# A change to a kernel

A Trainium2 kernel in Tile. Each change is traced through the code before it is run; then its result is given, and at the end why.

## The inputs

From the reference program:

~~~python
D_MODEL = 1024
BATCH = 1
SEQ = 256
DEPTH = 1
GRID_W = 64
HEAD_DIM = 64
NA_HEADS = 8
NA_WIN_H = 8
NA_WIN_W = 16
GQA_HEADS = 8
GQA_KV_HEADS = 2
Q_BLOCK = 128
ROPE_THETA = 10000.0
PEER_HEADS = 8
PEER_NKEYS = 128
PEER_EXPERTS = PEER_NKEYS * PEER_NKEYS
PEER_QDIM = 256
PEER_HALF = PEER_QDIM // 2
PEER_TOPK = 16
PEER_CHUNK = 128
EPS = 1e-6
NA_WIDTH = NA_HEADS * HEAD_DIM
GQA_Q_WIDTH = GQA_HEADS * HEAD_DIM
GQA_KV_WIDTH = GQA_KV_HEADS * HEAD_DIM
IN_SPLITS = (NA_WIDTH, NA_WIDTH, NA_WIDTH, GQA_Q_WIDTH, GQA_KV_WIDTH, GQA_KV_WIDTH, D_MODEL, D_MODEL)
IN_WIDTH = sum(IN_SPLITS)
IN_SPLIT_POINTS = tuple(int(p) for p in np.cumsum(IN_SPLITS)[:-1])
GDN_HEADS = 4
GDN_DK = 128
GDN_DV = 128
HG_HEADS = 4
HG_DK = 128
HG_DV = 128
GDN_QK = GDN_HEADS * GDN_DK
GDN_V = GDN_HEADS * GDN_DV
HG_K = HG_HEADS * HG_DK
HG_V = HG_HEADS * HG_DV
D_MIX = GDN_V + HG_V
D_IN = 2 * GDN_QK + 2 * GDN_V + 2 * GDN_HEADS + 2 * HG_K + 2 * HG_V
CONV_K = 4
CHUNK = 64
N_EXPERTS = 64
def setup_inputs(seed=0):
    out = dict(first_inputs(seed))
    for name, value in second_inputs(seed + 1).items():
        if name != "x":
            out[name + "_2"] = value
    return out
def setup_inputs(seed=0):
    import zlib
    import numpy as np
    out = dict(_drawn_inputs(seed))
    spreads = {}
    factors = {'norm1_w_2': 3.744,
     'gdn_norm_w_2': 34.458,
     'hg_lb_2': 8.0,
     'hg_norm_w_2': 28.356,
     'final_norm_w_2': 8.798,
     'norm2_w_2': 8.0,
     'router_bias_2': 7.302}
    for name, (base, spread) in spreads.items():
        noise = np.random.default_rng([zlib.crc32(name.encode()), seed]).standard_normal(out[name].shape)
        drawn = base * np.exp(spread * noise) if base else spread * noise
        out[name] = jnp.asarray(drawn.astype(out[name].dtype))
    for name, factor in factors.items():
        out[name] = (out[name] * factor).astype(out[name].dtype)
    return out
~~~

## The kernel

This version passes the check below. Parts that the changes do not touch are left out, as marked.

~~~python
from contextlib import ExitStack
from functools import partial
from itertools import chain
import numpy as np
import concourse.bass as bass
import concourse.tile as tile
from concourse import mybir
from concourse._compat import with_exitstack
F32 = mybir.dt.float32
F32R = mybir.dt.float32r
BF = mybir.dt.bfloat16
U32 = mybir.dt.uint32
AF = mybir.ActivationFunctionType
OP = mybir.AluOpType
AX = mybir.AxisListType
PSUM = bass.MemoryType.PSUM
P = 128
T = 256
D = 1024
NC8 = 8
# ... lines 21 to 24 left out
def setup(tc, ctx):
    e = Env()
    e.tc, e.nc, e.ctx = tc, tc.nc, ctx
    e.const = ctx.enter_context(tc.tile_pool(name="const", bufs=1))
    e.stage = ctx.enter_context(tc.tile_pool(name="stage", bufs=1))
    e.ps = ctx.enter_context(tc.tile_pool(name="ps", bufs=1, space=PSUM))
    e.res = ctx.enter_context(tc.tile_pool(name="res", bufs=1))
    e.n = 0
    e.raw_bufs, e.w_bufs, e.mm_bufs, e.att_bufs, e.tr_bufs, e.overflow = 4, 2, 4, 2, 2, True
    e.scr = ("nscr", 1)
    nc = e.nc
    e.ident = e.const.tile([P, P], F32, name="ident")
# ... lines 37 to 43 left out
def uid(e, s):
    e.n += 1
    return f"{s}_{e.n}"
# ... lines 47 to 50 left out
def split(e, hi, lo, src, eng=None):
    e.nc.scalar.activation(hi, src, AF.Copy)
    (eng or e.nc.vector).tensor_sub(lo, src, hi.bitcast(F32))
# ... lines 54 to 66 left out
    (eng or e.nc.scalar).dma_start(t, bass.AP(tensor=src.tensor, offset=src.offset + off, ap=[[0, P], [1, n]]))
    return t
def rstd(e, pool, ss, n, inv, name, act=False):
# ... lines 70 to 72 left out
        nc.scalar.activation(s, ss, AF.Sqrt, bias=e.eps, scale=inv)
        nc.vector.reciprocal(y, s)
        return y
    nc.vector.tensor_scalar(s, ss, inv, EPS, op0=OP.mult, op1=OP.add)
# ... lines 77 to 88 left out
    e.nc.scalar.activation(e.junk, after, func, bias=e.eps, scale=0.0)
def transposed(e, h, tt, dst_hi, dst_lo, nch=NC8, c0=0):
# ... lines 91 to 100 left out
def norm_rows(e, pool, x, g, out):
    nc = e.nc
    ss = pool.tile([P, 1], F32, tag="nss", name=uid(e, "nss"), bufs=2)
    scr = pool.tile([P, D], F32, tag=e.scr[0], name=uid(e, "nscr"), bufs=e.scr[1])
    nc.scalar.activation(scr, x, AF.Square, accum_out=ss)
    r = rstd(e, pool, ss, 1, 1.0 / D, "nr", True)
    nc.vector.scalar_tensor_tensor(out, x, r, g, op0=OP.mult, op1=OP.mult)
def block1_mix(e, a, x, begin):
    nc, tc = e.nc, e.tc
    ctx, cin = ExitStack(), ExitStack()
    keep = ctx.enter_context(tc.tile_pool(name="b1k", bufs=1))
    pool = cin.enter_context(tc.tile_pool(name="b1", bufs=1))
    wk = cin.enter_context(tc.tile_pool(name="b1w", bufs=2))
    ps = e.ps
# ... lines 115 to 121 left out
    hT = [keep.tile([P, NC8, T], F32R, tag=f"hT{i}", name=f"hT{i}") for i in range(2)]
    for tt in range(2):
# ... lines 124 to 128 left out
    def stationary(blk, out, eng=None):
# ... lines 130 to 134 left out
        p = ps.tile([P, 512], F32, tag="mm", name=uid(e, "pqk"), bufs=e.mm_bufs)
# ... lines 136 to 138 left out
        pt = [ps.tile([P, 512], F32, tag="mm", name=uid(e, "pmv"), bufs=e.mm_bufs) for _ in range(2)]
# ... lines 140 to 152 left out
    def attention(pair, q_of, k_of, v_of, bias_of, dst):
        PT = []
        for j in range(2):
# ... lines 156 to 159 left out
            S = wk.tile([P, 2, T], F32, tag="S", name=uid(e, "S"), bufs=2)
            mx = wk.tile([P, 2], F32, tag="mx", name=uid(e, "mx"), bufs=3)
            sm = wk.tile([P, 2], F32, tag="sm", name=uid(e, "sm"), bufs=3)
            if bias_of is not None:
# ... lines 164 to 168 left out
                src, sc = S, 1.0
            else:
                nc.vector.tensor_reduce(mx, pS, axis=AX.X, op=OP.max, negate=True)
                nc.vector.tensor_scalar(mx, mx, 0.125, None, op0=OP.mult)
                src, sc = pS, 0.125
            for i in range(2):
                nc.scalar.activation(S[:, i], src[:, i], AF.Exp, bias=mx[:, i:i + 1], scale=sc,
                                     accum_out=sm[:, i:i + 1])
# ... lines 177 to 205 left out
    for tt, p in enumerate(moving(range(0, 4), 512, 2)):
# ... lines 207 to 211 left out
    ss = wk.tile([P, 2, 10], F32, tag="ss", name="ss", bufs=1)
    qks = []
    for tt in range(2):
# ... lines 215 to 224 left out
    for tt, qk in enumerate(qks):
# ... lines 226 to 254 left out
    def gate(b):
        p = ps.tile([P, 512], F32, tag="mm", name=uid(e, "pg"), bufs=e.mm_bufs)
# ... lines 257 to 279 left out
    wk = ctx.enter_context(tc.tile_pool(name="b1o", bufs=2))
# ... lines 281 to 286 left out
            p = ps.tile([P, 2, T], F32, tag="mm", name=uid(e, "pp"), bufs=e.mm_bufs)
# ... lines 288 to 305 left out
    for nh in range(2):
        pt = [ps.tile([P, 512], F32, tag="mm", name=uid(e, "po"), bufs=e.mm_bufs) for _ in range(2)]
# ... lines 308 to 314 left out
        for tt in range(2):
            if nh == 1:
                out_chunks(pt, w, range(4), tt)
            xs = x[tt][:, nh * 512:(nh + 1) * 512]
# ... lines 319 to 366 left out
def peer_norm(e, a, x, s):
# ... lines 368 to 371 left out
    wk = wx.enter_context(e.tc.tile_pool(name="pn", bufs=1, side="right"))
    g = row(e, wk, a["norm2_g"], D, "g2", eng=nc.sync)
    ss = [wk.tile([P, 2], F32, name=f"pss{t}") for t in range(2)]
    def done(t, nh):
        half = [slice(k * 512, (k + 1) * 512) for k in range(2)]
# ... lines 377 to 388 left out
def peer(e, a, x, away, s, side, after, finish):
    nc = e.nc
    ps = e.ps
# ... lines 392 to 409 left out
    sc = [rp.tile([P, 16, P], F32, name=f"scores{t}") for t in range(2)]
# ... lines 411 to 414 left out
        p = ps.tile([P, 512], F32, tag="mm", name=uid(e, "pq"), bufs=e.mm_bufs)
# ... lines 416 to 423 left out
        for tt in range(2):
# ... lines 425 to 427 left out
    sk, last = None, None
    for b in range(16):
# ... lines 430 to 432 left out
        last = now
    last()
    slot = [rq.tile([P, T], F16, name=f"slot{k}") for k in range(4)]
# ... lines 436 to 447 left out
        for tt in range(2):
# ... lines 449 to 492 left out
            be = rp.tile([P, 8, 16], F32, tag="be", name=uid(e, "be"))
# ... lines 494 to 577 left out
    acc = [[ps.tile([P, 512], F32, tag="mm", name=f"acc{t}{n}", bufs=e.mm_bufs) for n in range(2)] for t in range(2)]
# ... lines 579 to 586 left out
    def mm_out(j, w, h, tt, ns=range(2)):
# ... lines 588 to 594 left out
        for tt in range(2):
# ... lines 596 to 621 left out
    held = [(j, *load_out(j, partial(load_in, w), (extra[2 * i:2 * i + 2] if i < 2 else None)))
            for i, (j, w) in enumerate(zip(order[-TAIL:], room))]
# ... lines 624 to 641 left out
def modulation(e, a, pools, load):
    nc = e.nc
    mod = []
    for i, (pool, n) in enumerate(zip(pools, (2, 4))):
        o = len(mod) * D
        acc = pool.tile([P, n * D], F32, name=f"ada{i}")
# ... lines 648 to 706 left out
def mixer_start(e, a, x, m, tail, load_w):
# ... lines 708 to 713 left out
    ss = [pool.tile([P, 6], F32, tag="mss", name=f"mss{t}", bufs=2) for t in range(2)]
    half = [slice(k * 512, (k + 1) * 512) for k in range(2)]
# ... lines 716 to 723 left out
    def norm(t, eng, between=None):
# ... lines 725 to 741 left out
    def turn(t):
        for k, s in enumerate(half):
            transposed(e, h[t][:, s], t, *m.hT, nch=4, c0=4 * k)
    pf = [None, None]
    def project(t, blks=range(4)):
        if 0 in blks:
            pf[t] = e.ps.tile([P, 512], F32, tag="mm", name=uid(e, "pmv"), bufs=e.mm_bufs)
        for i in blks:
            wh, wl = (v.rearrange("p (c n) -> p c n", c=2) for v in ws[i])
            for k in range(2):
                c, s = 2 * i + k, slice(t * P, (t + 1) * P)
                mm3(e, pf[t], m.hT[0][:, c, s], m.hT[1][:, c, s], wh[:, k], wl[:, k], c == 0, c == NC8 - 1)
# ... lines 754 to 758 left out
    turn(0)
    ws.append(load(3))
    project(0, range(3))
    r.append(norm(1, nc.vector))
    turn(1)
# ... lines 764 to 767 left out
    def fetch():
        if m.todo:
            nm, b = m.todo.pop(0)
            m.ready[nm, b] = m.load(a[nm][b], eng=slow(nm, b))
# ... lines 772 to 782 left out
def mixer(e, a, x, m):
    nc = e.nc
    ps = e.ps
    slow = m.slow
    hT, mod, al, dtb, lb, lc = m.hT, m.mod, m.al, m.dtb, m.lb, m.lc
    ctx = ExitStack()
    pool = ctx.enter_context(e.tc.tile_pool(name="mix", bufs=1))
    wk = ctx.enter_context(e.tc.tile_pool(name="mixw", bufs=2))
# ... lines 791 to 803 left out
    def weights(nm, b, c):
        return [w.rearrange("p (c n) -> p c n", c=c) for w in m.ready.pop((nm, b), None) or m.load(a[nm][b], eng=slow(nm, b))]
    def stationary(blk, name):
        p = ps.tile([P, 512], F32, tag="mm", name=uid(e, name), bufs=e.mm_bufs)
        wh, wl = weights("w2a", blk, NC8)
        for c in range(NC8):
            mm3(e, p[:, :T], wh[:, c], wl[:, c], hT[0][:, c], hT[1][:, c], c == 0, c == NC8 - 1)
        return p[:, :T]
    def moving(blks, src, lhs, name="pmv", per=4):
        pt = [ps.tile([P, 512], F32, tag="mm", name=uid(e, name), bufs=e.mm_bufs) for _ in range(2)]
        for i0 in range(0, 4, per):
            w = [weights(src, b, 2) for b in blks[i0:i0 + per]]
            for tt in range(2):
                s = slice(tt * P, (tt + 1) * P)
                for i, (wh, wl) in enumerate(w):
                    for k in range(2):
                        c = 2 * (i0 + i) + k
                        mm3(e, pt[tt], lhs[0][:, c, s], lhs[1][:, c, s], wh[:, k], wl[:, k], c == 0, c == NC8 - 1)
# ... lines 822 to 828 left out
    def conv(i, hd):
# ... lines 830 to 832 left out
        nc.scalar.activation(y, p, AF.Copy, scale=w[:, 3:4])
        m.fetch()
        for j in range(3):
            d = 3 - j
            nc.vector.scalar_tensor_tensor(y[:, d:], p[:, :T - d], w[:, j:j + 1], y[:, d:], op0=OP.mult, op1=OP.add)
        return partial(conv_end, i, hd, y)
    def conv_end(i, hd, y):
        if i == 2:
            m.mark = nc.scalar.activation(y, y, AF.Silu)
            pv = ps.tile([P, 2, P], F32, tag="tr", name=uid(e, "pv"), bufs=e.tr_bufs)
            for b in range(2):
                nc.tensor.transpose(pv[:, b], y[:, b * P:(b + 1) * P], e.ident)
# ... lines 845 to 849 left out
        nc.scalar.activation(sq, qk[i][:, hd], AF.Square)
# ... lines 851 to 881 left out
    for tt in range(2):
        nc.tensor.transpose(pt[:, tt], ba[:, tt * P:(tt + 1) * P], e.ident[:8, :8])
    nc.scalar.activation(beta, pt[:, :, 0:4], AF.Sigmoid)
    nc.vector.tensor_tensor(z, pt[:, :, 4:8], dtb[:, None, :].to_broadcast([P, 2, 4]), op=OP.add)
# ... lines 886 to 889 left out
    nc.vector.scalar_tensor_tensor(gl, z, -1.0, al[:, None, :].to_broadcast([P, 2, 4]), op0=OP.mult, op1=OP.mult)
    for lf in lfs:
        nc.scalar.activation(lf, lf, AF.Ln)
    for tt, kk in enumerate(kks):
        pk = ps.tile([P, 4, P], F32, tag="tr", name=uid(e, "pkb"), bufs=e.tr_bufs)
        for hd in range(4):
            nc.tensor.transpose(pk[:, hd], kk[:, hd * P:(hd + 1) * P], e.ident)
        nc.vector.tensor_copy(kB[:, :, tt * P:(tt + 1) * P], pk)
    ends.append(conv(1, 1))
    ends.pop(0)()
    for tt, lf in enumerate(lfs):
# ... lines 901 to 903 left out
        nc.scalar.activation(bl[:, :, tt * P:(tt + 1) * P], pb, AF.Copy)
    for hd in (2, 3):
        ends.append(conv(1, hd))
# ... lines 907 to 909 left out
    nc.vector.scalar_tensor_tensor(nk, ssq[1], EPS, rk, op0=OP.add, op1=OP.mult)
# ... lines 911 to 926 left out
    idb = e.ident[:, None, :].to_broadcast([P, 4, P])
    def delta():
# ... lines 929 to 936 left out
        for hd in range(4):
            pg = ps.tile([P, 2, T], F32, tag="att", name=uid(e, "pg"), bufs=e.att_bufs)
            for b in range(2):
                g1 = gl[:, b, hd:hd + 1].to_broadcast([P, P])
                s = slice(b * P, (b + 1) * P)
                nc.tensor.matmul(pg[:, 0, s], g1, tri, start=True, stop=True)
                nc.tensor.matmul(pg[:, 1, s], g1, cross, start=True, stop=b == 0)
                if b:
                    nc.tensor.matmul(pg[:, 1, s], gl[:, 0, hd:hd + 1].to_broadcast([P, P]), ones,
                                     start=False, stop=True)
            dec = []
            for b in range(2):
                s = slice(b * P, T)
                n = T - b * P
                X = wk.tile([P, T], F32, tag="X", name=uid(e, "X"), bufs=2)
                nc.vector.scalar_tensor_tensor(X[:, :n], pg[:, 1, s], gcol[:, 1, b, hd:hd + 1], cmask[:, :n],
                                               op0=OP.subtract, op1=OP.add)
                nc.vector.scalar_tensor_tensor(X[:, :n], pg[:, 0, s], gcol[:, 0, b, hd:hd + 1], X[:, :n],
                                               op0=OP.subtract, op1=OP.add)
                nc.scalar.activation(X[:, :n], X[:, :n], AF.Exp)
                dec.append(X)
            for b in range(2):
                s = slice(b * P, T)
# ... lines 960 to 973 left out
        for b in range(2):
            pl = ps.tile([P, 4, P], F32, tag="tr", name=uid(e, "pl"), bufs=e.tr_bufs)
            for hd in range(4):
                nc.tensor.transpose(pl[:, hd], N[b][:, hd], e.ident)
            L = pool.tile([P, 4, P], F32, name=f"L{b}")
            nc.scalar.activation(L, pl, AF.Copy)
            Lt.append(L)
            R.append(pool.tile([P, 4, P], F32, name=f"R{b}"))
            Tm.append(pool.tile([P, 4, P], F32, name=f"Tm{b}"))
            for dst, src, lv in ((R[b], N[b], lvl), (Tm[b], L, lvt)):
                nc.vector.tensor_tensor(dst, src, lv[:, 0:1].to_broadcast([P, 4, P]), op=OP.mult)
                nc.vector.tensor_tensor(dst, idb, dst, op=OP.subtract)
            yield
        for k in range(1, 7):
            for b in range(2):
                Lm = wk.tile([P, 4, P], F32, tag="mid", name=uid(e, "Lm"), bufs=4)
                nc.vector.tensor_tensor(Lm, Lt[b], lvt[:, k:k + 1].to_broadcast([P, 4, P]), op=OP.mult)
                py = ps.tile([P, 4, P], F32, tag="att", name=uid(e, "py"), bufs=e.att_bufs)
                for hd in range(4):
                    nc.tensor.matmul(py[:, hd], Lm[:, hd], R[b][:, hd], start=True, stop=True)
                Y = wk.tile([P, 4, P], F32, tag="mid", name=uid(e, "Y"), bufs=4)
                nc.scalar.activation(Y, py, AF.Copy)
# ... lines 996 to 999 left out
                if k < 6:
                    pt = ps.tile([P, 4, P], F32, tag="tr", name=uid(e, "pt"), bufs=e.tr_bufs)
                    for hd in range(4):
                        nc.tensor.transpose(pt[:, hd], R[b][:, hd], e.ident)
                    nc.scalar.activation(Tm[b], pt, AF.Copy)
            yield
        for b in range(2):
# ... lines 1007 to 1014 left out
            nc.scalar.activation(W[b], pw, AF.Copy)
            yield
    AT = [pool.tile([P, 4, P], F32, name=f"AT{b}") for b in range(3)]
    last = []
    def hgrn():
        for b in range(2):
            nc.gpsimd.memset(AT[b], 0.0)
            pd = ps.tile([P, 4, P], F32, tag="att", name=uid(e, "pd"), bufs=e.att_bufs)
            for hd in range(4):
                s = slice(b * P, (b + 1) * P)
# ... lines 1025 to 1027 left out
        for k in range(8):
            h = 1 << k
            X = wk.tile([P, 4, T], F32, tag="HX", name=uid(e, "HX"), bufs=1)
            Z = wk.tile([P, 4, T], F32, tag="HZ", name=uid(e, "HZ"), bufs=2)
            if h <= 64:
                n = 1024 // (2 * h)
                b3 = flat(bl).rearrange("p (n f j) -> p n f j", f=2, j=h)
                x3 = flat(X).rearrange("p (n f j) -> p n f j", f=2, j=h)
                anc = b3[:, :, 0, h - 1:h].to_broadcast([P, n, h])
# ... lines 1037 to 1041 left out
            else:
                tot = [bl[:, :, 64 * i + 63:64 * i + 64].to_broadcast([P, 4, 64]) for i in range(4)]
                c = [slice(64 * i, 64 * i + 64) for i in range(4)]
                nc.vector.tensor_tensor(X[:, :, c[0]], tot[0], bl[:, :, c[0]], op=OP.subtract)
                nc.vector.tensor_tensor(X[:, :, c[0]], X[:, :, c[0]], tot[1], op=OP.add)
                nc.vector.tensor_tensor(X[:, :, c[1]], tot[1], bl[:, :, c[1]], op=OP.subtract)
                nc.vector.tensor_copy(X[:, :, c[2]], bl[:, :, c[2]])
                nc.vector.tensor_tensor(X[:, :, c[3]], bl[:, :, c[3]], tot[2], op=OP.add)
            nc.scalar.activation(X, X, AF.Exp)
            last[:] = [X]
            z3, x3, k3, q3 = (flat(t).rearrange("p (n f j) -> p n f j", f=2, j=h) for t in (Z, X, kB, qB))
            nc.vector.tensor_tensor(z3[:, :, 0], x3[:, :, 0], k3[:, :, 0], op=OP.mult)
            nc.vector.tensor_tensor(z3[:, :, 1], x3[:, :, 1], q3[:, :, 1], op=OP.mult)
            if h <= 64:
                for b in range(2):
                    s = slice(b * P, (b + 1) * P)
# ... lines 1058 to 1060 left out
                    nc.vector.copy_predicated(AT[b], lvl[:, k:k + 1].to_broadcast([P, 4, P]).bitcast(U32), pz)
            else:
# ... lines 1063 to 1065 left out
                nc.scalar.activation(AT[2], pz, AF.Copy)
# ... lines 1067 to 1069 left out
    def gates():
        for s in range(2):
            for tt, p in enumerate(moving(range(8 + 4 * s, 12 + 4 * s), "w2b", hT)):
                nc.scalar.activation(g[s][tt], p, AF.Copy)
            yield
        iB.append(pool.tile([P, 2, 512], F32, tag="qk0", name="iB"))
        for tt, p in enumerate(moving(range(4, 8), "w2b", hT)):
            nc.scalar.activation(iB[0][:, tt], p, AF.Copy)
# ... lines 1078 to 1080 left out
    with e.tc.issue_after(m.mark.ins):
        while chains:
            for i, (c, rate) in enumerate(chains):
# ... lines 1084 to 1092 left out
    for tt in range(2):
# ... lines 1094 to 1096 left out
        nc.vector.tensor_tensor(gA[tt], gA[tt], gnw[:, None, :].to_broadcast([P, 4, P]), op=OP.mult)
# ... lines 1098 to 1100 left out
    warm(e, AF.Sqrt, last[0][:, 0, 0:1])
    po = []
    for tt, tag in enumerate(("att", "mm")):
        pa, pb = (ps.tile([P, 4, P], F32, tag=tag, name=uid(e, "po"), bufs=e.att_bufs if tag == "att" else e.mm_bufs)
# ... lines 1105 to 1111 left out
        for hd in range(4):
            s = slice(hd * P, (hd + 1) * P)
# ... lines 1114 to 1118 left out
        po.append((pa, pb))
    ss = []
    def stats(tt):
# ... lines 1122 to 1124 left out
        nc.scalar.activation(sq, pa, AF.Square)
        nc.vector.tensor_reduce(sa, sq, axis=AX.X, op=OP.add)
        nc.vector.tensor_mul(sa, sa, rq[:, tt])
        nc.vector.tensor_mul(sa, sa, rq[:, tt])
        nc.scalar.activation(sq, pb, AF.Square, accum_out=sb)
        ra, rb = rstd(e, wk, sa, 4, 1.0 / P, "ro", True), rstd(e, wk, sb, 1, 1.0 / 512, "rb", True)
        nc.vector.tensor_mul(ra, ra, rq[:, tt])
        ss.append((ra, rb))
    o = [m.pool.tile([P, D], F32, tag="mh", name=uid(e, "o"), bufs=2) for _ in range(2)]
    def out_a(tt):
        for hd in range(4):
            nc.vector.scalar_tensor_tensor(o[tt][:, hd * P:(hd + 1) * P], po[tt][0][:, hd], ss[tt][0][:, hd:hd + 1],
                                           gA[tt][:, hd], op0=OP.mult, op1=OP.mult)
    def out_b(tt):
        nc.vector.scalar_tensor_tensor(o[tt][:, 512:], po[tt][1].rearrange("p a b -> p (a b)"), ss[tt][1], gB[tt],
# ... lines 1140 to 1142 left out
    t0 = turned(e, o[0], 0, 0, *hT)
    out_b(0)
    t1 = turned(e, o[0], 4, 0, *hT)
# ... lines 1146 to 1148 left out
    m.po = [ps.tile([P, 512], F32, tag="mm", name=uid(e, "po"), bufs=e.mm_bufs) for _ in range(2)]
# ... lines 1150 to 1153 left out
    t0, t1 = turned(e, o[1], 0, 1, *hT), turned(e, o[1], 4, 1, *hT)
# ... lines 1155 to 1159 left out
def turned(e, h, q, tt, dst_hi, dst_lo):
    p = e.ps.tile([P, 4, P], F32, tag="tr", name=uid(e, "ptr"), bufs=e.tr_bufs)
    for k in range(4):
        e.nc.tensor.transpose(p[:, k], h[:, (q + k) * P:(q + k + 1) * P], e.ident)
    dh, dl = (d[:, q:q + 4, tt * P:(tt + 1) * P] for d in (dst_hi, dst_lo))
    e.nc.scalar.activation(dh, p, AF.Copy)
    return lambda: e.nc.vector.tensor_sub(dl, p, dh.bitcast(F32))
def out_block(e, m, tt, i):
    wh, wl = (w.rearrange("p (c n) -> p c n", c=2) for w in m.w[i])
    s = slice(tt * P, (tt + 1) * P)
    for k in range(2):
        c = 2 * i + k
        mm3(e, m.po[tt], m.hT[0][:, c, s], m.hT[1][:, c, s], wh[:, k], wl[:, k], c == 0, c == NC8 - 1)
# ... lines 1173 to 1206 left out
NE = 64
STATIC = 3
# ... lines 1209 to 1216 left out
def wide_load(e, raw, parts):
    raw, parts = ([q[:2] for q in r for _ in range(q[-1])] for r in (raw, parts))
    raw = [(*q, "raw") for q in raw]
    def load(src, whole=False, eng=None):
        raw.append(raw.pop(0))
        pool, bufs, tag = raw[-1]
# ... lines 1223 to 1226 left out
        parts.append(parts.pop(0))
        pool, bufs = parts[-1]
        hi, lo = (pool.tile([P, 1024], F32R, tag=g, name=uid(e, g), bufs=bufs) for g in ("whi", "wlo"))
        split(e, hi, lo, t, eng)
# ... lines 1231 to 1233 left out
def shared(*ranks, base=0):
    out, lo = [], 0
    for r, n in ranks:
        out.append((r, lo, lo + n, base))
        lo += n
    return out
def columns(unit):
    n = next(n for n in (P, 64, 32) if not any((hi - lo) % n for _, lo, hi, _ in unit))
    return [(slice(t, t + n), i) for i, (_, lo, hi, _) in enumerate(unit) for t in range(lo, hi, n)]
def mixture():
# ... lines 1244 to 1249 left out
    at = ([0.15, 0.33, 0.84], None, None, [0.0, 0.3, 0.8])
    order = sorted((at[k][j] if at[k] else (j + 0.5) / len(us), k, u) for k, us in enumerate(kinds) for j, u in enumerate(us))
    return [u for _, _, u in order]
def blocks_of(units):
    order = []
    for u in range(len(units) + 1):
        for (which, n, v) in ((0, 4, u), (1, 2, u - 1)):
            if 0 <= v < len(units):
                order += [(which, k, q[0]) for k in range(n) for q in units[v]]
    return order
def moe(e, a, x, m, late, out):
    nc, tc, ps = e.nc, e.tc, e.ps
    ctx = ExitStack()
    early = ctx.enter_context(tc.tile_pool(name="moe0", bufs=1))
    wk = ctx.enter_context(tc.tile_pool(name="moew", bufs=2))
    mod = m.mod
    load = wide_load(e, [(early, RAW0), (e.stage, e.raw_bufs)], [])
    def add_to(t, p, n, g):
        s = slice(n * 512, (n + 1) * 512)
        v = wk.tile([P, 512], F32, tag="t5", name=uid(e, "t5"))
        nc.vector.tensor_mul(v, p, g[:, s])
        nc.vector.tensor_add(x[t][:, s], x[t][:, s], v)
    h = [wk.tile([P, D], F32, tag=t, name=uid(e, "eh"), bufs=1) for t in ("yh", "yl")]
    ssn = wk.tile([P, 2, 3], F32, tag="ssn", name="ssn", bufs=1)
    wb = []
    def square(tt, n):
        s = slice(n * 512, (n + 1) * 512)
        nc.scalar.activation(h[tt][:, s], x[tt][:, s], AF.Square, accum_out=ssn[:, tt, n:n + 1])
    def normed(tt, r, n):
        s = slice(n * 512, (n + 1) * 512)
        nc.vector.scalar_tensor_tensor(h[tt][:, s], x[tt][:, s], r, mod[4][:, s], op0=OP.mult, op1=OP.mult)
        nc.vector.tensor_add(h[tt][:, s], h[tt][:, s], mod[3][:, s])
# ... lines 1282 to 1284 left out
    add_to(0, m.po[0], 0, mod[2])
    square(0, 0)
    wg = [load(a["ws_gu"][b], True) for b in range(2)]
    for i in range(4):
        out_block(e, m, 1, i)
        wb.append(m.load(a["w_out_2"][4 + i]))
    po = m.po
    m.w, m.po = wb, [ps.tile([P, 512], F32, tag="mm", name=uid(e, "po"), bufs=e.mm_bufs) for _ in range(2)]
    for i in range(4):
        out_block(e, m, 0, i)
    add_to(1, po[1], 0, mod[2])
    wg.append(load(a["ws_gu"][2], True))
    wr = load(a["w_router"], True)
    square(1, 0)
    add_to(0, m.po[0], 1, mod[2])
# ... lines 1300 to 1304 left out
    hs = [pool.tile([P, 2, D], F32R, name=f"hs{i}") for i in range(2)]
    hT = pool.tile([P, NC8, T], F32, tag="ehT", name="ehT")
# ... lines 1307 to 1310 left out
    def turn_in(tt, n):
        p = ps.tile([P, 4, P], F32, tag="tr", name=uid(e, "ptr"), bufs=e.tr_bufs)
        for k in range(4):
            nc.tensor.transpose(p[:, k], h[tt][:, (4 * n + k) * P:(4 * n + k + 1) * P], e.ident)
        nc.scalar.activation(hT[:, 4 * n:4 * n + 4, tt * P:(tt + 1) * P], p, AF.Copy)
    for n in range(2):
        turn_in(0, n)
    add_to(1, m.po[1], 1, mod[2])
# ... lines 1319 to 1329 left out
    bias = row(e, pool, a["router_bias"], NE, "rb", eng=nc.gpsimd)
    def gu_block(pg, x, b, w):
        for k in range(2):
            c = 2 * b + k
            nc.tensor.matmul(pg, x[:, c], w[:, k * 512:(k + 1) * 512], start=c == 0, stop=c == NC8 - 1)
    def gu_unit(pg, xx, b, unit, ws):
        for k in range(2):
            c = 2 * b + k
            for (t, i) in columns(unit):
                nc.tensor.matmul(pg[t], xx[:, c, t], ws[i][:, k * 512:(k + 1) * 512], start=c == 0, stop=c == NC8 - 1)
    def swiglu(pg, gt=1.0):
        h = wk.tile([P, 256], F32, tag="eh", name=uid(e, "hh"))
        nc.scalar.activation(h, pg[:, :256], AF.Silu)
        nc.vector.scalar_tensor_tensor(h, h, gt, pg[:, 256:], op0=OP.mult, op1=OP.mult)
        return h
    def turn(h):
        pt = ps.tile([P, 2, P], F32, tag="att", name=uid(e, "phT"), bufs=e.att_bufs)
        for k in range(2):
            nc.tensor.transpose(pt[:, k], h[:, k * P:(k + 1) * P], e.ident)
        th = wk.tile([P, 2, P], F32, tag="th", name=uid(e, "th"))
        nc.scalar.activation(th, pt, AF.Copy)
        return th
    def dn_block(py, th, k, cols, w, last=True):
        for q in range(2):
            for (t, i) in cols:
                nc.tensor.matmul(py[q][t], th[:, k, t], w[i][:, q * 512:(q + 1) * 512], start=k == 0, stop=last and k == 1)
    def down():
        return [ps.tile([P, 512], F32, tag="att", name=uid(e, "py"), bufs=e.att_bufs) for _ in range(2)]
    pg = [ps.tile([P, 512], F32, tag="mm", name=uid(e, "pgu"), bufs=e.mm_bufs) for _ in range(2)]
# ... lines 1359 to 1365 stand in the diff
    wg.append(load(a["ws_gu"][3], True))
    for n in range(2):
        turn_in(1, n)
    load.raw.extend([(mod[k], None, None) for k in (2, 4)])
# ... lines 1370 to 1383 stand in the diff
    for tt in range(2):
        nc.tensor.transpose(pt[:, tt], lg[:, tts[tt]], e.ident[:NE, :NE])
# ... lines 1386 to 1393 stand in the diff
    load.raw[:] = (mine[used:] + [q for q in load.raw if q[0] is not early]
                   + [(e.stage, e.w_bufs, t) for _ in range(e.w_bufs) for t in ("whi", "wlo")] + mine[:used])
    units = [[(r, 0, P, 0)] for r in range(STATIC)] + mixture()
    sched = blocks_of(units)
    pre = []
    while sched[len(pre)][2] < STATIC:
        which, b, r = sched[len(pre)]
        pre.append(load((a["w_gu"], a["w_dn"])[which][(4, 2)[which] * r + b], True))
    hsh, psh = [], []
# ... lines 1403 to 1409 stand in the diff
    for tt in range(2):
        for g in range(8):
            nc.vector.max(m8[:, tt, g], sel[:, tt, g * 8:(g + 1) * 8])
    gs = pool.tile([P, 2, 8], F32, name="gs")
    nc.vector.tensor_tensor(gs, m8[:, :, :, 0], m8[:, :, :, 1], op=OP.add)
    gm = pool.tile([P, 2, 8], F32, name="gm")
    g8 = pool.tile([P, 2, 8], F32, name="g8")
    gi = pool.tile([P, 2, 8], U32, name="gi")
    gf = pool.tile([P, 2, 8], F32, name="gf")
    eq = pool.tile([P, 2, 8, 4], F32, name="geq")
    for tt in range(2):
# ... lines 1421 to 1428 stand in the diff
    nc.vector.tensor_reduce(gm, eq, axis=AX.X, op=OP.add)
    t1 = pool.tile([P, 2, 8], F32, name="gt1")
    nc.vector.tensor_scalar(t1, gm, -MASKED, MASKED, op0=OP.mult, op1=OP.add)
    g4 = lambda t: t.rearrange("p t (g k) -> p (t g) k", k=8)
    b4 = lambda t: t.rearrange("p t g -> p (t g)")[:, :, None].to_broadcast([P, 16, 8])
    nc.vector.tensor_tensor(g4(sel), g4(sel), b4(gm), op=OP.mult)
    nc.vector.tensor_tensor(g4(sel), g4(sel), b4(t1), op=OP.add)
    mk = pool.tile([P, 2, NE], F32, name="mk")
    for tt in range(2):
        nc.vector.max(g8[:, tt], sel[:, tt])
# ... lines 1439 to 1451 stand in the diff
    for tt in range(2):
        nc.tensor.matmul(pp[:, tt], tri[:, 0], mb[:, tt], start=True, stop=tt == 0)
        if tt:
            nc.tensor.matmul(pp[:, tt], tri[:, 1], mb[:, 0], start=False, stop=True)
    nc.tensor.matmul(pp[:, 2], tri[:, 1], mb[:, 0], start=True, stop=False)
# ... lines 1457 to 1463 stand in the diff
    place = {}
    def where_from(r):
        return (num, V0) if r < STATIC else (place["pos"], place["V"])
    def select(us):
        S = wk.tile([P, 2, 2, P], F32R, tag="S", name=uid(e, "S"), bufs=2)
        for u, unit in enumerate(us):
            i = 0
            while i < len(unit):
                r, lo, hi, base = unit[i]
                n = 1
                while i + n < len(unit) and unit[i + n][0] == r + n and unit[i + n][2] - unit[i + n][1] == hi - lo:
                    n += 1
                i += n
                w = hi - lo
                nc.vector.tensor_tensor(S[:, :, u, lo:lo + n * w].rearrange("p t (r s) -> p t r s", r=n),
                                        io1[:, None, None, base:base + w].to_broadcast([P, 2, n, w]),
                                        where_from(r)[0][:, :, r:r + n, None].to_broadcast([P, 2, n, w]), op=OP.is_equal)
        return us, S
    def tables(us, S):
# ... lines 1483 to 1485 left out
        for u, unit in enumerate(us):
# ... lines 1487 to 1494 left out
        xg = pool.tile([P, NC8, 2, P], F32, tag="xg", name=uid(e, "xg"), bufs=2)
        return S, St, [sv[:, u, 1:2] for u in range(n)], xg, us
    def gather(g, q):
# ... lines 1498 to 1501 left out
        for i, tt in steps:
            nc.tensor.matmul(p[:, :n].rearrange("p u n -> p (u n)"), hs[i][:, tt, q * P:(q + 1) * P],
                             S[:, tt, :n].rearrange("p u n -> p (u n)"), start=(i, tt) == steps[0],
                             stop=(i, tt) == steps[-1])
        nc.scalar.activation(xg[:, q, :n], p[:, :n], AF.Copy)
    idn = e.ident[:NE, :NE]
    big = pool.tile([NE, 3, NE], F32, name="big")
    col = pool.tile([NE, 4], F32, name="col")
    nc.vector.tensor_tensor(big[:, 0], key[:NE], idn, op=OP.mult)
    nc.vector.tensor_reduce(col[:, 0:1], big[:, 0], axis=AX.X, op=OP.add)
    nc.vector.tensor_tensor(big[:, 1], pp[:NE, 2], idn, op=OP.mult)
    nc.vector.tensor_reduce(col[:, 2:3], big[:, 1], axis=AX.X, op=OP.add)
    nc.vector.tensor_scalar(big[:, 2], key[:NE], col[:, 0:1], None, op0=OP.is_gt)
    nc.vector.tensor_reduce(col[:, 1:2], big[:, 2], axis=AX.X, op=OP.add)
    perm = pool.tile([NE, NE], F32, name="perm")
    nc.vector.tensor_scalar(perm, io[:NE, :NE], col[:, 1:2], None, op0=OP.is_equal)
# ... lines 1518 to 1524 stand in the diff
    more = pool.tile([1, 6], F32, name="more")
    nc.vector.tensor_reduce(more[:, 0:1], pl[:, 1, :STATIC + 1], axis=AX.X, op=OP.max)
    nc.vector.tensor_scalar(more[:, 0:1], more[:, 0:1], -128.0, 0.0, op0=OP.add, op1=OP.max)
    for k, (r, n) in enumerate(((WIDE, 96.0), (MID, 64.0), (LIGHT, 32.0), (REST, 0.0)), 1):
        nc.vector.tensor_scalar(more[:, k:k + 1], pl[:, 1, r:r + 1], -n, 0.0, op0=OP.add, op1=OP.max)
# ... lines 1530 to 1539 stand in the diff
        nc.tensor.transpose(pt[:, 1, tt], gate[:, tt], e.ident)
    shared_down(1, 0)
    for q in range(4):
        gather(first_group, q)
    tT = pool.tile([NE, 2, 2, P], F32, name="tT")
    nc.vector.tensor_copy(tT, pt)
    pr = ps.tile([P, 2, 2, NE], F32, tag="tr", name="pr", bufs=e.tr_bufs)
    for k in range(2):
        for tt in range(2):
            nc.tensor.matmul(pr[:, k, tt], tT[:, k, tt], perm, start=True, stop=True)
    shared_down(1, 1)
    for q in range(4, 8):
        gather(first_group, q)
    pos = pool.tile([P, 2, NE], F32, name="pos")
    nc.vector.tensor_copy(pos, pr[:, 0])
    V = pool.tile([P, 2, NE, 2], F32, name="V")
    nc.vector.tensor_copy(V[:, :, :, 1], pr[:, 1])
    for tt in range(2):
        nc.vector.tensor_copy(V[:, tt, :, 0], cst[:, 1, tt:tt + 1].to_broadcast([P, NE]))
    place.update(pos=pos, V=V)
    def run(units, acc=(), new=None, ready=()):
        groups = [units[i:i + 2] for i in range(0, len(units), 2)]
        where = {}
        def address(r):
            if r not in where:
                where[r] = [nc.values_load(lst[:, k, r:r + 1], engines=[mybir.EngineType.SP], min_val=0,
                                           max_val=(4, 2)[k] * (NE - 1)) for k in range(2)]
            return where[r]
        order = blocks_of(units)
        ready = list(ready)
        taken = [0]
        def ahead(n=LEAD):
            while len(ready) < min(len(order), taken[0] + n):
# ... lines 1573 to 1575 left out
                ready.append(load(src[bass.ds(v + b, 1)].rearrange("o p n -> (o p) n"), True))
# ... lines 1577 to 1581 left out
        def combine(v, St, yh, yl):
            if not acc:
                acc.extend([ps.tile([P, 512], F32, tag="mm", name=uid(e, f"acc{t}"), bufs=e.mm_bufs) for n in range(2)]
                           for t in range(2))
            for tt in range(2):
                for w, y in enumerate((yh, yl)):
                    for n in range(2):
                        nc.tensor.matmul(acc[tt][n], St[:, tt * P:(tt + 1) * P], y[:, n * 512:(n + 1) * 512],
                                         start=first and v == 0 and w == 0, stop=v == len(units) - 1 and w == 1)
# ... lines 1591 to 1601 left out
        first = not acc
        acc = list(acc)
        h = y = None
        for u in range(len(units) + 1):
            gi, i = divmod(u, 2)
            if u < len(units):
# ... lines 1608 to 1612 left out
                n, xx, fast = len(units[u]), cur[3][:, :, i], len(todo) > 4
                pg = ps.tile([P, 512], F32, tag="tr", name=uid(e, "pgu"), bufs=e.tr_bufs)
# ... lines 1615 to 1619 left out
            for b in range(4):
                if u < len(units):
                    gu_unit(pg, xx, b, units[u], weights(n))
                if b == 1 and h is not None:
                    th = turn(h)
# ... lines 1625 to 1627 left out
                if later and b == 1:
                    S = select(groups[gi + 2])
# ... lines 1630 to 1632 left out
            done = h
            if u < len(units):
                h = swiglu(pg, cur[2][i])
                here = cur[1][:, i]
            if y is not None:
                combine(u - 2, *y)
                y = None
            ahead()
            if done is not None:
                py = down()
                for k in range(2):
                    dn_block(py, th, k, columns(units[u - 1]), weights(len(units[u - 1])))
                yh = wk.tile([P, D], F32R, tag="yh", name=uid(e, "yh"), bufs=1)
# ... lines 1646 to 1678 stand in the diff
            v = [nc.values_load(moreu[:, k:k + 1], min_val=0, max_val=T) for k in range(5)]
            with tc.If(v[4] > 0):
                run([shared((r, 64), (r + 1, 64)) for r in range(REST, NE, 2)])
            with tc.If(v[3] > 0):
                run([shared((r, 64), (r + 1, 64), base=32) for r in range(LIGHT, REST, 2)])
            with tc.If(v[2] > 0):
                run([shared((r, 64), (r + 1, 64), base=64) for r in range(MID, LIGHT, 2)]
                    + [shared((r, 64), (r + 1, 64), base=P) for r in (MID, MID + 2)])
            with tc.If(v[1] > 0):
                run([shared((r, P), base=96) for r in range(WIDE, MID)]
# ... lines 1689 to 1695 stand in the diff
    wr = np.zeros((1024, 128), np.float32)
    wr[:, :64] = i["w_router_2"][0]
    o["w_router"] = blocks(wr, 8, 128)[0]
    o["router_bias"] = i["router_bias_2"][0]
    g, u = i["w_gate_2"][0], i["w_up_2"][0]
    gu = np.stack([g, u], 2).reshape(64, 4, 2, 128, 512)
    o["w_gu"] = np.ascontiguousarray(gu.transpose(0, 1, 3, 2, 4)).reshape(256, 128, 1024)
    o["w_dn"] = i["w_down_2"][0].reshape(128, 128, 1024)
    gu = np.stack([i["ws_gate_2"][0], i["ws_up_2"][0]], 1).reshape(4, 2, 128, 512)
    o["ws_gu"] = np.ascontiguousarray(gu.transpose(0, 2, 1, 3)).reshape(4, 128, 1024)
    o["ws_dn"] = i["ws_down_2"][0].reshape(2, 128, 1024)
    c = np.zeros((128, 2, 128), np.float32)
    s = np.arange(128)
# ... lines 1709 to 1716 left out
def kernel_body(ctx, tc, a, out):
# ... lines 1718 to 1726 left out
    def side(load):
        mp = ctx.enter_context(tc.tile_pool(name="modp", bufs=1, side="right"))
        mp2 = late.enter_context(tc.tile_pool(name="modp2", bufs=1, side="right"))
        m.mod, step, finish, m.ones = modulation(e, a, (mp2, mp), load)
        yield 5.0
        for b in range(6 * NC8):
# ... lines 1733 to 1735 left out
    def after():
        m.pool = late.enter_context(tc.tile_pool(name="mixc", bufs=1, side="right"))
        m.load = wide_load(e, [(e.stage, e.raw_bufs)], [(m.pool, 2, 1), (m.pool, 2, 1), (e.stage, 2)])
        m.hT = [m.pool.tile([P, NC8, T], F32R, tag=f"mhT{i}", name=f"mhT{i}") for i in range(2)]
        room = [[t[:, 4 * k:4 * k + 4].rearrange("p a b -> p (a b)") for k in range(2)] for t in m.hT]
# ... lines 1741 to 1769 left out
~~~

## The check

Each version is built for the chip and then run in the instruction-level simulator with its race detector on. The run must end, and the outputs must be finite and agree with the reference within bounds. A version can fail by a data race, a semaphore race, a deadlock, NaN or inf, wrong values, a read of memory that it has not written, or a refusal by the build. The simulator fills memory that was never written with NaN and refuses most reads of bytes that still belong to an earlier tile. Tile gives a tile its slot at its first write; tiles of one tag take their slots in the order in which the code first writes them, while other ready work may be reordered; a deadlock over slots is found when the kernel is built.

## Change 1, to the kernel above

~~~diff
--- before.py
+++ after.py
@@ -1359,7 +1359,13 @@
     tts = [slice(tt * P, (tt + 1) * P) for tt in range(2)]
     def shared_up(tt, b):
         gu_block(pg[tt], hT[:, :, tts[tt]], b, wg[b])
-    for b in range(3):
+    wr = wr.rearrange("p (c n) -> p c n", c=NC8)
+    p = ps.tile([P, 512], F32, tag="mm", name="prt", bufs=e.mm_bufs)
+    def scores(tt):
+        for c in range(NC8):
+            nc.tensor.matmul(p[:, tts[tt]], wr[:, c], hT[:, c, tts[tt]], start=c == 0, stop=c == NC8 - 1)
+    scores(0)
+    for b in range(2):
         shared_up(0, b)
     for n in range(2):
         normed(1, r, n)
@@ -1370,14 +1376,7 @@
     fw = mod[3]
     nc.gpsimd.dma_start(fw, bass.AP(tensor=a["final_norm_w"].tensor, offset=a["final_norm_w"].offset,
                                     ap=[[0, P], [1, D]]))
-    wr = wr.rearrange("p (c n) -> p c n", c=NC8)
-    p = ps.tile([P, 512], F32, tag="mm", name="prt", bufs=e.mm_bufs)
-    for c in range(NC8):
-        nc.tensor.matmul(p[:, :T], wr[:, c], hT[:, c], start=c == 0, stop=c == NC8 - 1)
-    for tt in range(2):
-        nc.scalar.activation(hs[0][:, tt], h[tt], AF.Copy)
-        nc.gpsimd.tensor_sub(hs[1][:, tt], h[tt], hs[0][:, tt].bitcast(F32))
-    shared_up(0, 3)
+    scores(1)
     lg = wk.tile([NE, T], F32, tag="lg", name="lg", bufs=1)
     nc.vector.tensor_copy(lg, p[:NE, :T])
     pt = ps.tile([P, 2, NE], F32, tag="tr", name="prtT", bufs=e.tr_bufs)
@@ -1386,8 +1385,11 @@
     sc = pool.tile([P, 2, NE], F32, name="esc")
     nc.scalar.activation(sc, pt, AF.Sigmoid)
     warm(e, AF.Silu, sc[:, 0, 0:1])
-    for b in range(4):
-        shared_up(1, b)
+    for tt in range(2):
+        nc.scalar.activation(hs[0][:, tt], h[tt], AF.Copy)
+        nc.gpsimd.tensor_sub(hs[1][:, tt], h[tt], hs[0][:, tt].bitcast(F32))
+    for tt, b in ((0, 2), (0, 3), (1, 0)):
+        shared_up(tt, b)
     wd = [load(a["ws_dn"][k], True) for k in range(2)]
     used = len(wg) + 1 + len(wd)
     mine = [q for q in load.raw if q[0] is early]
@@ -1403,7 +1405,10 @@
     def shared_down(tt, k):
         if k == 0:
             psh.append([ps.tile([P, 512], F32, tag="mm", name=uid(e, "py"), bufs=e.mm_bufs) for _ in range(2)])
-        dn_block(psh[tt], hsh[tt], k, [(slice(0, P), 0)], [wd[k]], last=False)
+            for n in range(2):
+                nc.tensor.matmul(psh[tt][n], e.ident, x[tt][:, n * 512:(n + 1) * 512], start=True, stop=False)
+        for n in range(2):
+            nc.tensor.matmul(psh[tt][n], hsh[tt][:, k], wd[k][:, n * 512:(n + 1) * 512], start=False, stop=False)
     sel = pool.tile([P, 2, NE], F32, name="esel")
     nc.vector.tensor_tensor(sel, sc, bias[:, None, :].to_broadcast([P, 2, NE]), op=OP.add)
     m8 = pool.tile([P, 2, 8, 8], F32, name="m8")
@@ -1421,8 +1426,6 @@
         nc.vector.max(g8[:, tt], gs[:, tt])
     for tt in range(2):
         nc.vector.max_index(gi[:, tt], g8[:, tt], gs[:, tt])
-    hsh.append(turn(swiglu(pg[0])))
-    shared_down(0, 0)
     nc.vector.tensor_copy(gf, gi)
     nc.vector.tensor_tensor(eq, io[:, None, :8, None].to_broadcast([P, 2, 8, 4]),
                             gf[:, :, None, :4].to_broadcast([P, 2, 8, 4]), op=OP.is_equal)
@@ -1439,13 +1442,6 @@
     for tt in range(2):
         nc.vector.match_replace(mk[:, tt], g8[:, tt], sel[:, tt], TAKEN)
     nc.vector.tensor_tensor(mk, mk, sel, op=OP.not_equal)
-    gate = pool.tile([P, 2, NE], F32, name="gate")
-    nc.vector.tensor_mul(gate, sc, mk)
-    gsum = pool.tile([P, 2], F32, name="gsum")
-    nc.vector.tensor_reduce(gsum, gate, axis=AX.X, op=OP.add)
-    nc.vector.reciprocal(gsum, gsum)
-    nc.vector.tensor_tensor(gate, gate, gsum[:, :, None].to_broadcast([P, 2, NE]), op=OP.mult)
-    nc.vector.tensor_scalar(gate, gate, 2.5, None, op0=OP.mult)
     mb = pool.tile([P, 2, NE], BF, name="mb")
     nc.vector.tensor_copy(mb, mk)
     pp = ps.tile([P, 3, NE], F32, tag="tr", name="ppos", bufs=e.tr_bufs)
@@ -1457,7 +1453,7 @@
     nc.tensor.matmul(pp[:, 2], tri[:, 1], mb[:, 1], start=False, stop=True)
     key = pool.tile([P, NE], F32, name="key")
     nc.vector.scalar_tensor_tensor(key, pp[:, 2], 64.0, cst[:, 1, 2:2 + NE], op0=OP.mult, op1=OP.add)
-    shared_down(0, 1)
+    shared_up(1, 1)
     num = pool.tile([P, 2, NE], F32, name="num")
     nc.vector.scalar_tensor_tensor(num, pp[:, :2], 1.0, mk, op0=OP.add, op1=OP.mult)
     V0 = pool.tile([P, 2, STATIC, 2], F32, name="V0")
@@ -1518,7 +1514,6 @@
     pl = ps.tile([1, 2, NE], F32, tag="tr", name="plist", bufs=e.tr_bufs)
     nc.tensor.matmul(pl[:, 0], cst[:NE, 1, 0:1], perm, start=True, stop=True)
     nc.tensor.matmul(pl[:, 1], col[:, 2:3], perm, start=True, stop=True)
-    hsh.append(turn(swiglu(pg[1])))
     lst = pool.tile([1, 2, NE], U32, name="lst")
     for k in range(2):
         nc.vector.tensor_scalar(lst[:, k], pl[:, 0], (4.0, 2.0)[k], None, op0=OP.mult)
@@ -1530,10 +1525,25 @@
     nc.vector.tensor_reduce(more[:, 5:6], more[:, 0:5], axis=AX.X, op=OP.max)
     moreu = pool.tile([1, 6], U32, name="moreu")
     nc.vector.tensor_copy(moreu, more)
+    gate = pool.tile([P, 2, NE], F32, name="gate")
+    nc.vector.tensor_mul(gate, sc, mk)
+    gsum = pool.tile([P, 2], F32, name="gsum")
+    nc.vector.tensor_reduce(gsum, gate, axis=AX.X, op=OP.add)
+    nc.vector.reciprocal(gsum, gsum)
+    nc.vector.tensor_tensor(gate, gate, gsum[:, :, None].to_broadcast([P, 2, NE]), op=OP.mult)
+    nc.vector.tensor_scalar(gate, gate, 2.5, None, op0=OP.mult)
+    for k in range(2):
+        nc.vector.tensor_mul(wd[k], wd[k], mod[5])
+    hsh.append(turn(swiglu(pg[0])))
+    for b in (2, 3):
+        shared_up(1, b)
     for tt in range(2):
         nc.vector.tensor_copy(V0[:, tt, :, 0], cst[:, 1, tt:tt + 1].to_broadcast([P, STATIC]))
         nc.vector.tensor_copy(V0[:, tt, :, 1], gate[:, tt, :STATIC])
     first_group = tables(*select(units[:2]))
+    for k in range(2):
+        shared_down(0, k)
+    hsh.append(turn(swiglu(pg[1])))
     pt = ps.tile([NE, 2, 2, P], F32, tag="tr", name="pT", bufs=e.tr_bufs)
     for tt in range(2):
         nc.tensor.transpose(pt[:, 0, tt], num[:, tt], e.ident)
@@ -1646,33 +1656,37 @@
                 yl = wk.tile([P, D], F32R, tag="yl", name=uid(e, "yl"), bufs=1)
                 for n in range(2):
                     sn = slice(n * 512, (n + 1) * 512)
-                    split(e, yh[:, sn], yl[:, sn], py[n])
+                    yg = wk.tile([P, 512], F32, tag="t5", name=uid(e, "yg"))
+                    nc.vector.tensor_mul(yg, py[n], mod[5][:, sn])
+                    split(e, yh[:, sn], yl[:, sn], yg)
                 y = (before, yh, yl)
             before = here
         warm(e, AF.Sqrt, e.eps)
         combine(len(units) - 1, *y)
-        v = pool.tile([P, NC8, T], F32, tag="ehT", name=uid(e, "v"))
-        for tt in range(2):
-            half = [slice(n * 512, (n + 1) * 512) for n in range(2)]
-            vs = [v[:, 4 * tt + 2 * n:4 * tt + 2 * n + 2].rearrange("p a b -> p (a b)") for n in range(2)]
-            for n, s in enumerate(half):
-                nc.vector.tensor_mul(vs[n], acc[tt][n], mod[5][:, s])
-            for n, eng in enumerate((nc.vector, nc.gpsimd)):
-                eng.tensor_add(x[tt][:, half[n]], x[tt][:, half[n]], vs[n])
-    def final():
+        if first:
+            for tt in range(2):
+                for n in range(2):
+                    xs = x[tt][:, n * 512:(n + 1) * 512]
+                    nc.vector.tensor_add(xs, xs, acc[tt][n])
+        return acc
+    def final(acc):
         for tt in range(2):
             o = wk.tile([P, D], F32, tag=("yh", "yl")[tt], name=uid(e, "o"), bufs=1)
             ss = wk.tile([P, 2], F32, tag="oss", name=uid(e, "oss"))
             half = [slice(n * 512, (n + 1) * 512) for n in range(2)]
             for n, s in enumerate(half):
-                nc.scalar.activation(o[:, s], x[tt][:, s], AF.Square, accum_out=ss[:, n:n + 1])
+                nc.scalar.activation(o[:, s], acc[tt][n], AF.Square, accum_out=ss[:, n:n + 1])
             nc.vector.tensor_add(ss[:, 0:1], ss[:, 0:1], ss[:, 1:2])
             r = rstd(e, wk, ss[:, 0:1], 1, 1.0 / D, "nr", True)
-            for s in half:
-                nc.vector.scalar_tensor_tensor(o[:, s], x[tt][:, s], r, fw[:, s], op0=OP.mult, op1=OP.mult)
+            for n, s in enumerate(half):
+                nc.vector.scalar_tensor_tensor(o[:, s], acc[tt][n], r, fw[:, s], op0=OP.mult, op1=OP.mult)
                 nc.sync.dma_start(out[tt * P:(tt + 1) * P, s], o[:, s])
-    run(units, psh, first_group, pre)
-    final()
+    acc = run(units, psh, first_group, pre)
+    final(acc)
+    if e.overflow:
+        for tt in range(2):
+            nc.scalar.activation(x[tt][:, :512], acc[tt][0], AF.Copy)
+            nc.vector.tensor_copy(x[tt][:, 512:], acc[tt][1])
     m.auto()
     if e.overflow:
         with tc.If(nc.values_load(moreu[:, 5:6], min_val=0, max_val=T) > 0):
@@ -1689,7 +1703,7 @@
                     + [shared(*((r, 32) for r in range(q, q + 4)), base=224) for q in (WIDE, WIDE + 4)])
             with tc.If(v[0] > 0):
                 run([shared((r, P), base=P) for r in range(WIDE)])
-            final()
+            final([[x[tt][:, n * 512:(n + 1) * 512] for n in range(2)] for tt in range(2)])
     ctx.close()
 def lay3(i):
     o = {}
~~~

### Trace

1. Hunks, in the diff's order.
- Router matmuls become `scores(tt)`, writing `p` (tag "mm") in two column halves. `scores(0)` now precedes `pg[0]`; only `shared_up(0, 0..1)` follow it.
- `scores(1)` replaces the 256-column loop. The `hs` copies move after the sigmoid. `shared_up` runs (0,2), (0,3), (1,0).
- `shared_down` seeds `psh[tt][n]` with an identity matmul of `x`, then adds the `wd` products.
- Both down projections and the gate chain move later. `shared_up(1,1)` and (1,2), (1,3) are scattered.
- `wd[k]` is multiplied in place by `mod[5]`.
- In `run`, `yg` (tag "t5") holds `py*mod[5]` before the split. `x` is added only if `first`, and `acc` is returned.
- `final(acc)` reads PSUM; `acc` is copied to `x` before the overflow branch; the branch calls `final` on slices of `x`.

2. `scores`: are names and shapes good at both calls? The closure reads `p`, `wr`, `tts`. `turn_in` has its own local `p`, so nothing rebinds. `wr[:, c]` is [128,128] and `hT[:, c, tts[tt]]` is [128,128], so the output is 128 columns of `p`. `scores(0)` needs only token tile 0 of `hT`, written by `turn_in(0, n)` earlier; `scores(1)` follows `turn_in(1, n)`. `lg` reads `p[:NE, :T]` after both.

3. Does the second start in one bank damage the first half? `start` at c=0 of `scores(1)` clears the bank's written bits, not its data, as the Trainium skill's PSUM page states. Group 0 has had c=7 with stop, and no later matmul adds to columns 0 to 127. Each half keeps its sum.

4. Slots of "mm", four banks. Earlier holders are the two `po` tiles and two `m.po` tiles; their last readers are `add_to` calls, the latest being `add_to(1, m.po[1], 1, ...)`, before `scores(0)`. New first-write order: `prt`, `pg[0]`, `pg[1]`: three banks. `prt` is released by the `lg` copy. `pg[0]` is read last by `swiglu(pg[0])`, then `psh[0]` takes two banks at `shared_down(0,0)`; live: `pg[1]` and two, three. `swiglu(pg[1])` frees one, and `shared_down(1,0)` takes two: four in all. No wait points at an instruction that itself waits for that tile. `gather` and `tables` have left-out tags; `gather` ran in the earlier code between the `shared_down(1, ...)` calls with all four `psh` banks held, so it cannot need a fifth "mm" bank.

5. Are all accumulation blocks still issued? For tt=0, b = 0, 1, 2, 3 come before `swiglu(pg[0])`. For tt=1, b = 0 comes early, 1 after `key`, 2 and 3 before `swiglu(pg[1])`. `start=c == 0` falls in b=0 and stop in b=3, c=7. `pg[0]` and `pg[1]` have separate banks, so interleaving clears nothing. `wg[3]` is loaded before (0,3).

6. Weight slots held longer: can the 16 `pre` loads block? `blocks_of` gives 4, then 4+2, then 4+2 before unit 3 appears: 16. They are traced before `shared_up(1,1..3)`, which still read `wg[1..3]`. `RAW0` is left out, so its count is unseen. `mine[:used]` with used = 4+1+2 = 7 sits at the end of the rotation. If a `pre` load reaches such a slot, it waits for that slot's last reader, for `wg[3]` that is `shared_up(1,3)`. That needs `hT`, `wg[3]`, `pg[1]`, and PE work ahead of it, namely routing matmuls fed by VectorE. None reads a `pre` buffer, and `wd` is loaded ahead of `pre`. A wait is possible, a cycle is not shown. The entries `mod[2]` and `mod[4]`, raw tiles without slots, were read last by `add_to` and `normed(1, r, n)` before the extend.

7. `wd[k]` times `mod[5]`. `wd[k]` is [ff 128, 1024] and the multiplier varies along columns. Is `mod[5]` the same in every partition? `normed` uses `mod[4][:, s]` against token rows and the old code used `mod[5][:, s]` against token rows of both tiles, so with one batch it is a broadcast row, and scaling columns of the weight scales columns of the product. Could `mod[5]` have been overwritten? Only `mod[2]`, `mod[4]` join `load.raw` and `fw` is `mod[3]`. The multiply follows the load and precedes both `shared_down(0, k)` in the code, each tile's scaling happens once, and Tile orders them. Operands are SBUF on VectorE, legal.

8. `shared_down`. At k=0: `e.ident` (F32 [128,128]) against `x[tt]` half (F32, 512 columns), start=True, one per bank. Then `hsh[tt][:, 0]` [128,128] with `wd[0]` halves, start False; at k=1 likewise. `x[1]` upper half is complete after `add_to(1, m.po[1], 1, ...)`. Both operands are F32, the same types `dn_block` used. `hsh[0]` and `hsh[1]` use tag "th" with two slots; the third `th`, inside `run`, waits for `shared_down(0,1)`, which is ahead.

9. Moved gate chain: who reads `gate` before it is written? `V0[:, tt, :, 1]` and `nc.tensor.transpose(pt[:, 1, tt], gate[:, tt], ...)` both follow. `key`, `num` and `mb` use `mk` and `pp`. `sc` and `mk` are not rewritten in printed lines. `hs`, now later, is read in `gather`, which still follows; `h[tt]` keeps slots "yh"/"yl" until the `hs` copies and `tensor_sub` have read it, and `run` writes those tags after.

10. "tr", two slots: `prtT`, `ppos`, `plist`, then `pT`, `pr`. `plist` is fully read by `lst` and `more` before the next printed "tr" write. The phT transposes use "att". Nothing holds two and asks for a third.

11. `run` with `psh`: `first = not acc` is False, so `combine` never sets start and adds onto seed plus shared output. Stop comes on the last unit with w=1. `yg` is [P,512] on an existing tag with two slots, `py[n]` is one PSUM input with an SBUF `mod[5]`. The sum is x + mod5·(shared + routed), the old value.

12. `final(acc)`: ScalarE squares from PSUM into `o`; VectorE takes `acc[tt][n]` from PSUM, `r` and `fw` from SBUF, a single PSUM tensor input. Would ScalarE and VectorE meet in one bank? `r` depends on both squares of that tt, and Tile serialises same-bank pairs. Other tt use other banks.

13. Overflow: `acc` is copied to `x` before the branch, giving the full sum. Each `run` there has `acc=()`, so first is True, four fresh "mm" tiles start with start=True, and `x` gains the scaled result. The old `psh` banks have their last readers ahead of the `If`. `final` then receives four `x` slices indexed [tt][n], the shape it expects. `m.auto()` is left out, as is its effect.

14. Weighing. Every block is still issued once, the scale by `mod[5]` is applied once on each path, and bank counts peak at four. The riskiest access is the seeded `psh` group accumulated without start by `combine`; it closes on `first = not acc` being False and the ident matmul's `start=True`. The residual doubt is the unseen raw-slot list. Forecast: it passes.

Verdict before the run: it passes the check (chance of passing: 86 in 100).

### Result

The version passed the check. It also gave the right result on a Trainium2 chip.

## Why change 1 passed

A near version deadlocked:

~~~text
DeadlockException: Deadlock detected!
Tile acc0_3167_19050 (needed by I-18479, BassTileConditionalBlock from kernel.py::1693) is waiting for a slot of tag 'mm' of pool 'ps' (bufs=4); all of that tag's slots are held by py_2370_14415, py_2371_14416, py_2375_14436, py_2376_14437.
If the tiles on a line above must be live at the same time, raise bufs= for their tag or give some of them another tag.
  line 1779, in kernel: with _tile.TileContext(nc) as tc:
~~~

From that version to this one:

~~~diff
--- before.py
+++ after.py
@@ -1684,11 +1684,12 @@
     acc = run(units, psh, first_group, pre)
     final(acc)
+    if e.overflow:
+        for tt in range(2):
+            nc.scalar.activation(x[tt][:, :512], acc[tt][0], AF.Copy)
+            nc.vector.tensor_copy(x[tt][:, 512:], acc[tt][1])
     m.auto()
     if e.overflow:
         with tc.If(nc.values_load(moreu[:, 5:6], min_val=0, max_val=T) > 0):
             v = [nc.values_load(moreu[:, k:k + 1], min_val=0, max_val=T) for k in range(5)]
-            for tt in range(2):
-                for n in range(2):
-                    nc.scalar.activation(x[tt][:, n * 512:(n + 1) * 512], acc[tt][n], AF.Copy)
             with tc.If(v[4] > 0):
                 run([shared((r, 64), (r + 1, 64)) for r in range(REST, NE, 2)])
~~~

The weak place is PSUM tag "mm", with four slots. The main `run(units, psh, first_group, pre)` accumulates into the four "py" tiles of `psh`, so those fill the tag until their last reader. Each `run` inside the overflow `If` has empty `acc` and first writes four fresh "mm" tiles.

The near version read `acc[tt][n]` inside that `If`. A conditional block is scheduled as one unit, so the "py" tiles could be released only after the block, while the block itself needed their slots. The message shows the wait; its line 1693, counted in the near version's side of the diff, is the nested `with tc.If(v[4] > 0)`, inside the overflow `If` that held the reads: `acc0_3167_19050`, "needed by I-18479, BassTileConditionalBlock", waits for tag 'mm' with "bufs=4", all held by four `py_` tiles.

Here the copies `nc.scalar.activation(x[tt][:, :512], acc[tt][0], AF.Copy)` and `nc.vector.tensor_copy(x[tt][:, 512:], acc[tt][1])` stand before `m.auto()` and the `If`. They and the reads in `final(acc)` are the last uses of "py", so the slots free ahead of the block. Inside, only `x` carries the sum. The kernel before the change emptied `acc` into `v` within `run`, so nothing was held. The rule comes from the message and from how a conditional block is scheduled, not from the Trainium skill. The near version has no program, so nothing of it reached a chip.

The trace in hindsight. Step 13 decided it: it counted "four fresh "mm" tiles" for each inner `run` and found "The old `psh` banks have their last readers ahead of the `If`". It did not spell out the slot cycle, and step 14 ranked the seeded accumulation higher. Recounted: 4+6+6 = 16 loads, 4+1+2 = 7 for `used`, and a peak of four "mm" banks all hold. Step 4 rested on left-out lines of `gather` and `tables`; step 6 on the unseen `RAW0`; step 13 on the unseen `m.auto()`. The pass settles the raw-slot doubt for this build, since a slot deadlock would have been found there.

To carry over. When a change keeps an accumulator in PSUM past its old evacuation, check that its last read stands before any conditional block that first writes tiles of the same full tag; a read inside the block holds the slots the block needs.
